# A change to a kernel

A Trainium2 kernel in raw Bass. Each change is traced through the code before it is run; then its result is given, and at the end why.

## The inputs

From the reference program:

~~~python
D_MODEL = 1024
BATCH = 1
SEQ = 256
DEPTH = 2
DEC_BATCH = 1
DEC_SEQ = 256
PAST_LEN = 128
GLA_HEADS = 4
GLA_DK = 64
GLA_DV = 128
GLA_KW = GLA_HEADS * GLA_DK
GLA_WIDTH = GLA_HEADS * GLA_DV
GLA_GATE_RANK = 16
GLA_GATE_TEMP = 16.0
GLA_CHUNK = 64
HY_WIDTH = D_MODEL - GLA_WIDTH
HY_ORDER = 2
HY_DIRS = 2
HY_SHORT = 3
HY_BANDS = 8
HY_EMB = 1 + 2 * HY_BANDS
HY_FFN = 64
HY_N_FILT = HY_ORDER * HY_DIRS * HY_WIDTH
HY_FAST_DECAY = 0.3
HY_SLOW_DECAY = 1.5
HY_DECAY_TARGET = 1e-2
D_FF = -(-8 * D_MODEL // (3 * 256)) * 256
NORM_EPS = 1e-6
IN_SIZES = (GLA_KW, GLA_KW, GLA_WIDTH, GLA_WIDTH, 2 * GLA_GATE_RANK, (HY_ORDER + 1) * HY_WIDTH)
IN_WIDTH = sum(IN_SIZES)
kernel_name = "hybrid_gla_hyena_encoder"
_drawn_inputs = setup_inputs
def setup_inputs(seed: int = 0) -> dict:
    key = jax.random.key(seed)
    keys = jax.random.split(key, 26)
    def nrm(i, shape, scale):
        return scale * jax.random.normal(keys[i], shape, jnp.float32)
    L = DEPTH
    return {
        'x_prompt': nrm(0, (BATCH, SEQ, D_MODEL), 1.0),
        'x_sample': nrm(1, (DEC_BATCH, DEC_SEQ, D_MODEL), 1.0),
        'norm_mix': 1.0 + nrm(2, (L, D_MODEL), 0.02),
        'w_in': nrm(3, (L, D_MODEL, IN_WIDTH), D_MODEL ** -0.5),
        'gla_wg_f': nrm(4, (L, GLA_GATE_RANK, GLA_KW), GLA_GATE_RANK ** -0.5),
        'gla_bg_f': nrm(5, (L, GLA_KW), 0.1),
        'gla_wg_b': nrm(6, (L, GLA_GATE_RANK, GLA_KW), GLA_GATE_RANK ** -0.5),
        'gla_bg_b': nrm(7, (L, GLA_KW), 0.1),
        'gla_norm': 1.0 + nrm(8, (L, GLA_DV), 0.02),
        'hy_conv_w': nrm(9, (L, HY_SHORT, (HY_ORDER + 1) * HY_WIDTH), 0.5),
        'hy_conv_b': nrm(10, (L, (HY_ORDER + 1) * HY_WIDTH), 0.02),
        'hy_w1': nrm(11, (L, HY_EMB, HY_FFN), HY_EMB ** -0.5),
        'hy_b1': nrm(12, (L, HY_FFN), 0.1),
        'hy_freq1': 1.0 + nrm(13, (L, HY_FFN), 0.02),
        'hy_w2': nrm(14, (L, HY_FFN, HY_FFN), HY_FFN ** -0.5),
        'hy_b2': nrm(15, (L, HY_FFN), 0.1),
        'hy_freq2': 1.0 + nrm(16, (L, HY_FFN), 0.02),
        'hy_w3': nrm(17, (L, HY_FFN, HY_N_FILT), 0.01),
        'hy_skip': nrm(18, (L, HY_ORDER, HY_WIDTH), 0.1),
        'hy_norm': 1.0 + nrm(19, (L, HY_WIDTH), 0.02),
        'w_out': nrm(20, (L, D_MODEL, D_MODEL), D_MODEL ** -0.5),
        'norm_ffn': 1.0 + nrm(21, (L, D_MODEL), 0.02),
        'w_gate': nrm(22, (L, D_MODEL, D_FF), D_MODEL ** -0.5),
        'w_up': nrm(23, (L, D_MODEL, D_FF), D_MODEL ** -0.5),
        'w_down': nrm(24, (L, D_FF, D_MODEL), D_FF ** -0.5),
        'norm_final': 1.0 + nrm(25, (D_MODEL,), 0.02),
    }
def setup_inputs(seed=0):
    import zlib
    import numpy as np
    out = dict(_drawn_inputs(seed))
    spreads = {}
    factors = {'gla_bg_f': 3.488,
     'gla_bg_b': 3.5,
     'gla_norm': 5.228,
     'hy_freq1': 3.156,
     'hy_freq2': 2.682,
     'hy_norm': 2.991,
     'norm_ffn': 2.913,
     'norm_final': 2.812}
    for name, (base, spread) in spreads.items():
        noise = np.random.default_rng([zlib.crc32(name.encode()), seed]).standard_normal(out[name].shape)
        drawn = base * np.exp(spread * noise) if base else spread * noise
        out[name] = jnp.asarray(drawn.astype(out[name].dtype))
    for name, factor in factors.items():
        out[name] = (out[name] * factor).astype(out[name].dtype)
    return out
~~~

## The kernel

This version passes the check below. Parts that the changes do not touch are left out, as marked.

~~~python
import math
from contextlib import ExitStack
import numpy as np
import concourse.bass as bass
from concourse import mybir
F32 = mybir.dt.float32
F32R = mybir.dt.float32r
U8 = mybir.dt.uint8
ALU = mybir.AluOpType
ACT = mybir.ActivationFunctionType
P = 128
D_MODEL, SEQ, NSEQ, DEPTH = 1024, 256, 2, 2
TOK = SEQ * NSEQ
HEADS, DK, DV, RANK, TEMP = 4, 64, 128, 16, 16.0
HY, ORDERS = 512, 2
EMB, FFN_HY = 17, 64
# ... lines 17 to 21 left out
TT = TOK // P
# ... lines 23 to 38 left out
START_BANKS = ((0, 1), (2, 3), (6, 7), (4, 5))
FREE_BANKS = (0, 1, 6, 7)
# ... lines 41 to 50 stand in the diff
B_AT = {(13, 0): 0, (14, 1): 1, (17, 1): 2, (18, 0): 3, (20, 0): 4, (20, 1): 5, (22, 1): 6, (23, 0): 7}
W3_AT = {(5, 0): (0, 0), (5, 1): (0, 1), (7, 1): (1, 0), (8, 0): (1, 1)}
# ... lines 53 to 72 left out
K_DFT = K_FEAT + SEQ
K_INV = K_DFT + 4 * 2 * P
K_WIN = K_INV + 4 * SEQ
# ... lines 76 to 84 left out
PLACE = {g: i for i, g in enumerate(RINGED)}
class Signal:
    def __init__(self, sem, per_layer):
        self.sem, self.per_layer = sem, per_layer
    def at(self, L, n):
        return L * self.per_layer + n
class Steps:
    def __init__(self, sem):
        self.sem, self.n = sem, 0
    def next(self):
        self.n += 1
        return self.n
def build(nc, x_d, units_d, par_d, cst_d, mask_d, gain_d, y_d):
    with ExitStack() as ctx:
        base = (nc.sbuf_base + 63) // 64 * 64
        place = [base]
        def sb(name, cols, dt=F32, at=None):
            size = cols * (1 if dt == U8 else 4)
            off = at
            if at is None:
                off = place[0]
                place[0] += (size + 31) // 32 * 32
            return nc.alloc_sbuf_tensor_at(name, [P, cols], dt, offset=off)
        def sem(name):
            return ctx.enter_context(nc.semaphore(name))
        x = sb("x", TT * D_MODEL)[:, :].rearrange("p (t d) -> p t d", t=TT)
        h_hi = sb("h_hi", KT * TOK, F32R)[:, :].rearrange("p (k t) -> p k t", k=KT)
        h_lo = sb("h_lo", KT * TOK, F32R)[:, :].rearrange("p (k t) -> p k t", k=KT)
        w_raw = sb("w_raw", RAW * 1024)[:, :].rearrange("p (r c) -> p r c", r=RAW)
# ... lines 114 to 120 stand in the diff
        gain_at = place[0]
        gain = sb("gain", D_MODEL)
# ... lines 123 to 125 left out
        oss = sb("oss", HEADS * TT)
        u_tok = sb("u_tok", 2 * HY, at=xs_at)[:, :].rearrange("p (t c) -> p t c", t=2)
        prod = sb("prod", 2 * HY, at=xs_at + 8 * HY)[:, :].rearrange("p (r c) -> p r c", r=2)
        sq = sb("sq", 2 * D_MODEL, at=xs_at)[:, :].rearrange("p (s c t) -> p s c t", s=NSEQ, c=CT)
        sg = sb("sg", 2 * TOK, at=xs_at)[:, :].rearrange("p (r t) -> p r t", r=2)
        hid = sb("hid", 2 * TOK, at=xs_at + 8 * TOK)[:, :].rearrange("p (r t) -> p r t", r=2)
        mix = place[0]
        g12 = sb("g12", 2 * HEADS * TOK)
        g1 = g12[:, 0:HEADS * TOK].rearrange("p (h t) -> p h t", h=HEADS)
        g2 = g12[:, HEADS * TOK:2 * HEADS * TOK].rearrange("p (h t) -> p h t", h=HEADS)
        w_aside = sb("w_aside", 4 * 1024, F32R, at=mix)[:, :].rearrange("p (r v c) -> p r v c", r=2, v=2)
        cum_at = place[0]
        cum = sb("cum", HEADS * TOK)[:, :].rearrange("p (h t) -> p h t", h=HEADS)
        bt = sb("bt", HEADS * TOK)[:, :].rearrange("p (h t) -> p h t", h=HEADS)
# ... lines 140 to 146 stand in the diff
        kf = sb("kf", ORDERS * COMPS * HY)[:, :].rearrange("p (o f c) -> p o f c", o=ORDERS, f=COMPS)
        u_at = place[0]
        u = sb("u", 12 * TOK)[:, :].rearrange("p (c t) -> p c t", c=12)
# ... lines 150 to 152 left out
        hid_hi = sb("hid_hi", FT * TOK, F32R, at=mix)[:, :].rearrange("p (f t) -> p f t", f=FT)
        hid_lo = sb("hid_lo", FT * TOK, F32R, at=mix + 4 * FT * TOK)[:, :].rearrange("p (f t) -> p f t", f=FT)
        net_at = u_at + 8 * 4 * TOK
        assert mix + 8 * FT * TOK <= net_at
        ab = [t.rearrange("p (t k) c -> p t k c", t=2) for t in (spec, u[:, 8:12])]
        arg = sb("arg", SEQ, at=net_at)
        turn = sb("turn", SEQ, at=net_at + 4 * SEQ)
        hid1 = sb("hid1", SEQ, at=net_at + 8 * SEQ)
        hid_a = sb("hid_a", SEQ, at=gain_at)
        hid_b = sb("hid_b", SEQ, at=gain_at + 4 * SEQ)
        glr_t = sb("glr_t", TOK, at=ring_at + 16 * TOK)
        zlog = u[:, 0:HEADS]
        zneg = v_tok.rearrange("p h t c -> p h (t c)")
        silu_r = kf[:, 0]
        rstd = kf[:, 1, 0]
        mg_hi = sb("mg_hi", HEADS * TOK, F32R, at=cum_at)[:, :].rearrange("p (k t) -> p k t", k=HEADS)
        mg_lo = sb("mg_lo", HEADS * TOK, F32R, at=cum_at + 4 * HEADS * TOK)[:, :].rearrange("p (k t) -> p k t", k=HEADS)
# ... lines 170 to 176 stand in the diff
        feat = cst[0:EMB, K_FEAT:K_FEAT + SEQ]
        skip_sel = cst[:, K_ID + SKIP_ROW:K_ID + SKIP_ROW + P]
# ... lines 179 to 181 left out
        ps = ctx.enter_context(nc.psum_tensor("ps", [P, 8, TOK], F32))
# ... lines 183 to 211 left out
        hy_rms = Signal(sem("s_hy_rms"), 1)
        osq = Signal(sem("s_osq"), 4)
# ... lines 214 to 219 stand in the diff
        ahi = Signal(sem("s_ahi"), 8)
        alo = Signal(sem("s_alo"), 8)
# ... lines 222 to 233 left out
        zmin = Signal(sem("s_zmin"), 4)
# ... lines 235 to 242 left out
        xld = Signal(sem("s_xld"), 32)
        pair = Signal(sem("s_pair"), 16)
        cross = Signal(sem("s_cross"), 4)
        big = Signal(sem("s_big"), 4)
        put = Signal(sem("s_put"), 40)
# ... lines 248 to 250 left out
        op_ = Signal(sem("s_op"), 4)
        oc = Signal(sem("s_oc"), 4)
# ... lines 253 to 262 left out
        hlo = Signal(sem("s_hlo"), FT)
        dve = Steps(sem("s_dve"))
# ... lines 265 to 275 stand in the diff
            return t.rearrange("p (n e s) -> p n e s", e=2, s=s)
        def half(n):
            return slice(HALF * n, HALF * n + HALF)
        def tok(tt):
            return slice(P * tt, P * tt + P)
        block = ctx.enter_context(nc.Block())
        @block.sync
        def _(sp):
# ... lines 284 to 292 left out
            for L in range(DEPTH):
                for n in range(UNITS):
# ... lines 295 to 297 left out
                    if L == 0 and n == 1:
                        sp.dma_start(mask_f, mask_d).then_inc(s_mask, 16)
# ... lines 300 to 317 left out
        def _(act):
            def hi_unit(g):
# ... lines 320 to 327 left out
                else:
                    act.wait_ge(pair.sem, pair.at(g // UNITS, 16))
                nc.scalar.activation(w_tile(g, 0), w_raw[:, g % RAW], ACT.Copy).then_inc(s_hi, 1)
# ... lines 331 to 340 left out
            def x_root(b, tt):
                act.wait_ge(xpre.sem, xpre.at(b, tt + 1))
                act.wait_ge(xsq.sem, xsq.at(b, 2 * tt + 2))
                nc.scalar.activation(rs[:, tt:tt + 1], ss[:, 2 * tt + 1:2 * tt + 2], ACT.Sqrt,
                                     bias=rs[:, TT + tt:TT + tt + 1], scale=1.0 / D_MODEL).then_inc(xrt.sem, 1)
            def x_round(b, tt):
                for n in range(2):
                    act.wait_ge(xt.sem, xt.at(b, 2 * tt + n + 1))
                    nc.scalar.activation(h_hi[:, 4 * n:4 * n + 4, tok(tt)],
                                         ps[:, norm_banks(b)[tt][n], :].rearrange("p (k t) -> p k t", k=4),
                                         ACT.Copy).then_inc(xhi.sem, 1)
# ... lines 352 to 372 left out
            def round_tile(L, n):
                act.wait_ge(normed.sem, normed.at(L, n + 1))
                dst, src = (mg_hi[:, n], silu_r[:, n]) if n < HEADS else (mh_hi[:, n - HEADS], u[:, 8 + n - HEADS])
                nc.scalar.activation(dst, src, ACT.Copy).then_inc(ahi.sem, 1)
            def sine_of(L, n, dst, rows):
                act.wait_ge(turned.sem, turned.at(L, n + 1))
                nc.scalar.activation(dst[0:rows, :], arg[0:rows, :], ACT.Sin).then_inc(sine.sem, 1)
# ... lines 380 to 384 left out
            def gate_logs(L):
# ... lines 386 to 389 left out
                for h in range(HEADS):
                    act.wait_ge(zabs.sem, zabs.at(L, h + 1))
                    a = acs.next()
                    nc.scalar.activation(zlog[:, h], zlog[:, h], ACT.Exp, scale=-1.0).then_inc(acs.sem, 1)
                for h in range(HEADS):
                    act.wait_ge(acs.sem, a - (HEADS - 1 - h))
                    nc.scalar.activation(zlog[:, h], zlog[:, h], ACT.Ln, bias=1.0).then_inc(zln.sem, 1)
            def shift_sums(L, h):
                act.wait_ge(scan.sem, scan.at(L, h + 1))
                b, c = (t[:, h].rearrange("p (s t) -> p s t", s=NSEQ) for t in (bt, cum))
                nc.scalar.activation(b[0:DK], c[0:DK], ACT.Copy)
                nc.scalar.activation(b[DK:P, :, 1:SEQ], c[DK:P, :, 0:SEQ - 1], ACT.Copy).then_inc(btd.sem, 1)
            def evacuate(L, t):
# ... lines 403 to 407 left out
                if kind == "glr":
                    nc.scalar.activation(glr_t[:, :], b, ACT.Copy).then_inc(glrt.sem, 1)
                elif kind == "v":
                    nc.scalar.activation(u[:, 8 + i], b, ACT.Copy).then_inc(evac.sem, 1)
# ... lines 412 to 415 left out
                else:
                    c = BRANCH[kind] + i
                    if kind == "hv":
                        act.wait_ge(scan.sem, scan.at(L, HEADS))
                    if kind == "x2":
# ... lines 421 to 458 stand in the diff
                act.wait_ge(vtp.sem, vtp.at(L, h + 1))
                if h == 0:
                    act.wait_ge(scan.sem, scan.at(L, HEADS))
                nc.scalar.activation(v_tok[:, h].rearrange("p t c -> p (t c)"), ps[:, 6 + h % 2, :],
# ... lines 463 to 471 stand in the diff
                    nc.scalar.activation(u_tok[:, t], ps[:, 6 + t, :], ACT.Copy).then_inc(utc.sem, 1)
            def hyena_square(L, s):
# ... lines 474 to 479 left out
                nc.scalar.activation(sq[:, s], u[:, 8:12, SEQ * s:SEQ * s + SEQ], ACT.Square).then_inc(sqd.sem, 1)
            norm(0, 0)
            for L in range(DEPTH):
# ... lines 483 to 490 stand in the diff
                        v_copy(L, V_AT[slot - 1, 1])
                    if (slot - 1, 1) in T_AT:
                        turn_copy(L, T_AT[slot - 1, 1])
                    for h in range(HEADS):
                        if slot == 4 * h + 5:
# ... lines 496 to 507 stand in the diff
                        round_tile(L, 0)
# ... lines 509 to 544 left out
                for f in range(FT):
# ... lines 546 to 553 left out
                    nc.scalar.activation(hid_hi[:, f], hid[:, f % 2], ACT.Copy).then_inc(hhi.sem, 1)
# ... lines 555 to 569 left out
        def _(pool):
# ... lines 571 to 583 left out
            def exponents(L, slot):
                hp = step_at(slot - 3)
# ... lines 586 to 590 left out
                for l in STEPS[p]:
                    s, n = LEVELS[l], lvl(h, l)
                    if n >= FACT:
                        old_h, old_l = divmod(n - FACT, len(LEVELS))
                        pool.wait_ge(pair.sem, pair.at(L, 4 * old_h + STEP_OF[old_l] + 1))
# ... lines 596 to 639 left out
        def _(v):
# ... lines 641 to 646 left out
            def x_mean(b, tt):
                v.wait_ge(xsq.sem, xsq.at(b, 2 * tt + 1))
                nc.vector.tensor_scalar(rs[:, TT + tt:TT + tt + 1], ss[:, 2 * tt:2 * tt + 1], 1.0 / D_MODEL, EPS,
                                        ALU.mult, ALU.add).then_inc(xpre.sem, 1)
# ... lines 651 to 662 left out
            def x_diagonal(b, tt):
                v.wait_ge(xrt.sem, xrt.at(b, tt + 1))
                a = dve.next()
                nc.vector.reciprocal(rs[:, tt:tt + 1], rs[:, tt:tt + 1]).then_inc(dve.sem, 1)
                v.wait_ge(dve.sem, a)
                nc.vector.tensor_scalar(diag[:, tt % 2], ident, rs[:, tt:tt + 1], None, ALU.mult).then_inc(xdg.sem, 1)
            def x_scale(b, tt):
                v.wait_ge(xrt.sem, xrt.at(b, tt + 1))
                a = dve.next()
                nc.vector.reciprocal(rs[:, tt:tt + 1], rs[:, tt:tt + 1]).then_inc(dve.sem, 1)
# ... lines 673 to 675 left out
                for n in range(2):
                    nc.vector.scalar_tensor_tensor(out=x[:, tt, half(n)], in0=x[:, tt, half(n)],
                                                   scalar=rs[:, tt:tt + 1], in1=gain[:, half(n)], op0=ALU.mult,
                                                   op1=ALU.mult).then_inc(xsd.sem, 1)
# ... lines 680 to 707 left out
            def reduce_turn(L, n, rows, bank, b, f):
# ... lines 709 to 714 left out
                nc.vector.tensor_scalar(t, ps[0:rows, bank, 0:SEQ], par[0:rows, b:b + 1], par[0:rows, f:f + 1],
                                        ALU.add, ALU.mult).then_inc(dve.sem, 1)
# ... lines 717 to 719 left out
                nc.vector.tensor_scalar(k, t, 1.0 / (2 * math.pi), magic, ALU.mult, ALU.add).then_inc(dve.sem, 1)
# ... lines 721 to 738 left out
            def window(L, o, t):
                for k in range(2):
                    n = 2 * t + k
                    v.wait_ge(abp.sem, abp.at(L, 4 * o + n + 1))
                    nc.vector.tensor_tensor(ab[o][:, t, k], ps[:, w3_bank(L, n), :], win[:, t], ALU.mult)\
                        .then_inc(abw.sem, 1)
            def gate_parts(L):
                for h in range(HEADS):
                    v.wait_ge(zabs.sem, zabs.at(L, h + 1))
                    nc.vector.tensor_scalar(zneg[:, h], ps[:, 2 + h, :], par[:, C_BG + h:C_BG + h + 1], 0.0,
                                            ALU.add, ALU.min).then_inc(zmin.sem, 1)
                nc.vector.memset(bt.rearrange("p h (s t) -> p (h s) t", s=NSEQ)[DK:P, :, 0:1], 0.0)
            def evacuate(L, t):
# ... lines 752 to 754 left out
                scale, fwd, bwd = (DK ** -0.5, g2, g1) if kind == "q" else (1.0, g1, g2)
                for n in range(2):
                    h = 2 * i + n
                    rows = slice(DK * n, DK * n + DK)
                    nc.vector.tensor_scalar(fwd[0:DK, h], b[rows], scale, None, ALU.mult)
                    last = nc.vector.tensor_scalar(bwd[DK:P, h], b[rows], scale, None, ALU.mult)
                last.then_inc(qk.sem, 1)
            def gate_sums(L, h):
                v.wait_ge(zln.sem, zln.at(L, h + 1))
                v.wait_ge(zmin.sem, zmin.at(L, h + 1))
                for s in range(NSEQ):
                    cols = slice(SEQ * s, SEQ * s + SEQ)
                    last = nc.vector.tensor_tensor_scan(cum[:, h, cols], zneg[:, h, cols], zlog[:, h, cols],
                                                        0.0, ALU.add, ALU.subtract)
                last.then_inc(scan.sem, 1)
            def scaled(L, slot):
                hp = step_at(slot - 4)
                if not hp:
                    return
                h, p = hp
                if p == 0:
                    v.wait_ge(qk.sem, qk.at(L, 3 + h // 2))
# ... lines 777 to 802 stand in the diff
                kind, i = KINDS[t]
                if kind not in BRANCH:
                    return
                c = BRANCH[kind] + i
                b = ps[:, t % 2, :].rearrange("p (s t) -> p s t", s=NSEQ)
                v.wait_ge(mid.sem, mid.at(L, CONVS[t]))
                a = dve.next()
                nc.vector.scalar_tensor_tensor(out=u_seq[:, c, :, 1:SEQ], in0=b[:, :, 0:SEQ - 1],
                                               scalar=par[:, C_CW + c:C_CW + c + 1], in1=u_seq[:, c, :, 1:SEQ],
                                               op0=ALU.mult, op1=ALU.add).then_inc(dve.sem, 1)
                v.wait_ge(dve.sem, a)
                nc.vector.scalar_tensor_tensor(out=u_seq[:, c, :, 0:SEQ - 1], in0=b[:, :, 1:SEQ],
                                               scalar=par[:, C_CW + 24 + c:C_CW + 25 + c],
                                               in1=u_seq[:, c, :, 0:SEQ - 1],
                                               op0=ALU.mult, op1=ALU.add).then_inc(conv.sem, 1)
            def products(L, n):
# ... lines 819 to 824 left out
                nc.vector.tensor_tensor(spec[:, 2 * d], ur, kr, ALU.mult)
                nc.vector.tensor_tensor(prod[:, 0], ui, ki, ALU.mult)
                nc.vector.tensor_tensor(prod[:, 1], ur, ki, ALU.mult)
                nc.vector.tensor_tensor(spec[:, 2 * d + 1], ui, kr, ALU.mult).then_inc(prd.sem, 1)
            def gating(L, n):
# ... lines 830 to 832 left out
                z = u[:, 4 * (o + 1) + 2 * b:4 * (o + 1) + 2 * b + 2, SEQ * s:SEQ * s + SEQ]
                nc.vector.tensor_tensor(z, ps[:, 6 + b, :].rearrange("p (c t) -> p c t", c=2), z, ALU.mult)\
# ... lines 835 to 841 stand in the diff
                v.wait_ge(evac.sem, evac.at(L, EVACS[U_OUT - HEADS + h]))
                nc.vector.scalar_tensor_tensor(out=silu_r[:, h], in0=ps[:, 2 + h, :], scalar=par[:, C_GN:C_GN + 1],
                                               in1=silu_r[:, h], op0=ALU.mult, op1=ALU.mult).then_inc(normed.sem, 1)
            norm(0)
            v.wait_ge(s_mask, 16)
            nc.vector.tensor_copy(mask.rearrange("p l d c -> p (l d c)"), mask_f).then_inc(s_pre0, 1)
            v.wait_ge(s_pre0, 1)
            v.wait_ge(s_par, 16)
            for L in range(DEPTH):
                for slot in range(U_OUT):
# ... lines 852 to 858 left out
                        products(L, D_AT[slot - 1, 1])
                    if slot:
# ... lines 861 to 868 stand in the diff
                        gate_sums(L, 0)
                    if KINDS[slot][0] in ("q", "k"):
# ... lines 871 to 882 left out
                    if slot == 21:
                        v.wait_ge(osum.sem, osum.at(L, HEADS))
                        nc.vector.tensor_scalar(oss[:, :], oss[:, :], 1.0 / DV, EPS, ALU.mult, ALU.add)\
# ... lines 886 to 899 stand in the diff
                        o_gate(L, 2)
                    if (slot, 0) in D_AT:
# ... lines 902 to 906 left out
                nc.vector.tensor_scalar(rstd, ps[:, 6, :], 1.0 / HY, EPS, ALU.mult, ALU.add).then_inc(hy_ms.sem, 1)
                v.wait_ge(hy_ms.sem, hy_ms.at(L, 1))
                nc.vector.reciprocal(rstd, rstd).then_inc(hy_inv.sem, 1)
                v.wait_ge(hy_rms.sem, hy_rms.at(L, 1))
                for c in range(CT):
                    nc.vector.scalar_tensor_tensor(out=u[:, 8 + c], in0=u[:, 8 + c],
                                                   scalar=par[:, C_HN + c:C_HN + c + 1], in1=rstd,
                                                   op0=ALU.mult, op1=ALU.mult).then_inc(normed.sem, 1)
                norm(2 * L + 1)
                for f in range(FT):
# ... lines 917 to 920 left out
                    nc.vector.tensor_tensor(hid[:, f % 2], ps[:, 3 + 2 * (f % 2), :], sg[:, f % 2], ALU.mult)\
# ... lines 922 to 941 left out
        def _(pe):
# ... lines 943 to 947 left out
            def rows(banks, g, act_hi, act_lo, start, stop):
# ... lines 949 to 955 left out
            def first_unit(b, g, bank, n):
                pe.wait_ge(s_lo, g + 1)
                cols = slice(SEQ * n, SEQ * n + SEQ)
# ... lines 959 to 1018 left out
            def level_step(L, h, p):
                pe.wait_ge(xld.sem, xld.at(L, lvl(h, STEPS[p][-1]) + 1))
                ways = [slice(DK * way, DK * way + DK) for way in range(2)]
                if p == 0:
                    if h == 0:
                        pe.wait_ge(zmin.sem, zmin.at(L, HEADS))
                    else:
                        pe.wait_ge(put.sem, put.at(L, 10 * h))
                    xl = ring[:, lvl(h, 0) % FACT]
                    for q in range(NSEQ):
# ... lines 1029 to 1072 stand in the diff
                pe.wait_ge(evac.sem, evac.at(L, EVACS[t]))
                if h == 0:
# ... lines 1075 to 1082 left out
            def attend(L, h):
                pe.wait_ge(nearc.sem, nearc.at(L, h + 1))
                pe.wait_ge(cross.sem, cross.at(L, h + 1))
                pe.wait_ge(vtc.sem, vtc.at(L, h + 1))
# ... lines 1087 to 1093 stand in the diff
            def turn_o(L, h):
                pe.wait_ge(osc.sem, osc.at(L, h + 1))
                for n in range(TT):
                    last = nc.tensor.transpose(ps[:, 2 + h, P * n:P * n + P], v_tok[:, h, n], ident)
                last.then_inc(otp.sem, 1)
            def turn_tokens(L, i):
# ... lines 1100 to 1109 left out
                for t in range(2):
                    for c in range(CT):
                        last = nc.tensor.transpose(ps[:, 6 + t, P * c:P * c + P],
                                                   u[:, 4 * o + c, SEQ * s + P * t:SEQ * s + P * t + P], ident)
# ... lines 1114 to 1127 left out
            def back(L, n):
# ... lines 1129 to 1134 left out
                for c in range(2):
                    for f in range(COMPS):
                        last = nc.tensor.matmul(ps[:, 6 + b, SEQ * c:SEQ * c + SEQ],
# ... lines 1138 to 1140 left out
            def sum_square(L, s):
                pe.wait_ge(sqd.sem, sqd.at(L, s + 1))
                pe.wait_ge(gated.sem, gated.at(L, 7))
                for c in range(CT):
                    last = nc.tensor.matmul(ps[:, 6, SEQ * s:SEQ * s + SEQ], ones[:, :], sq[:, s, c],
                                            start=c == 0, stop=c == CT - 1)
# ... lines 1147 to 1158 stand in the diff
                elif slot == 1:
                    low_rank_gates(L)
# ... lines 1161 to 1185 left out
            for L in range(DEPTH):
# ... lines 1187 to 1285 left out
                for tt in range(TT):
                    for f in range(FT - GROUP, FT):
# ... lines 1288 to 1291 left out
                        last = rows(DOWN_BANKS[tt], g, hid_hi[:, f, tok(tt)], hid_lo[:, f, tok(tt)], False,
# ... lines 1293 to 1303 left out
def constants():
    t = np.arange(SEQ)
    n = 2 * SEQ
    def angle(f):
        return np.pi * ((t[:, None] * (2 * f[None, :] + 1)) % (2 * n)) / n
    f = np.arange(P)
    dft = np.stack([np.cos(angle(f)), -np.sin(angle(f)), np.cos(angle(f + P)), -np.sin(angle(f + P))])
# ... lines 1311 to 1313 left out
    pos = np.linspace(0.0, 1.0, SEQ, dtype=np.float32)
    w = (np.float32(2.0 * math.pi / SEQ) * np.arange(SEQ, dtype=np.float32))[:, None]
    bands = np.linspace(1e-4, 7.0, 8, dtype=np.float32)
    feats = np.concatenate([pos[:, None], np.cos(bands * w), -np.sin(bands * w)], axis=-1)
    slow, fast = math.log(1e-2) / 1.5, math.log(1e-2) / 0.3
    deltas = np.abs(np.linspace(slow, fast, HY, dtype=np.float32))
    win = np.exp(-pos[:, None] * deltas).reshape(2, P, HY).transpose(1, 0, 2).reshape(P, -1)
# ... lines 1321 to 1328 stand in the diff
        masks[:, l, 1] = same & (j // s % 2 == 1) & (i // s % 2 == 0)
    return cst, masks.reshape(P, -1)
def columns(v):
    return v.reshape(-1, P).T
def pack_units(a, L):
    def tiles(w):
        return w.reshape(KT, P, -1, P).transpose(2, 1, 0, 3).reshape(-1, P, KT * P)
    w_in = a["w_in"][L]
    first = {"q": 0, "k": 256, "v": 512, "r": 1024, "hv": 1568, "x1": 2080, "x2": 2592}
    cols = [np.tile(w_in[:, 1536:1568], (1, 4)) if kind == "glr" else w_in[:, first[kind] + P * i:first[kind] + P * i + P]
            for kind, i in KINDS]
    gate, up = tiles(a["w_gate"][L]), tiles(a["w_up"][L])
    return np.concatenate([
        tiles(np.concatenate(cols, axis=1)), a["w_out"][L].reshape(KT, P, D_MODEL),
        np.stack([gate, up], axis=1).reshape(-1, P, KT * P), a["w_down"][L].reshape(FT, P, D_MODEL),
    ])
def pack_par(a, L):
    par = np.zeros((P, N_PAR), np.float32)
# ... lines 1347 to 1350 left out
    for h in range(HEADS):
        k = slice(DK * h, DK * h + DK)
# ... lines 1353 to 1359 left out
    for d in range(2):
        rows = slice(FFN_HY * d, FFN_HY * (d + 1))
        par[rows, C_B2] = a["hy_b2"][L]
# ... lines 1363 to 1368 left out
def kernel(**inputs):
# ... lines 1370 to 1373 left out
    cst, masks = constants()
# ... lines 1375 to 1391 left out
~~~

## The check

Each version is built for the chip and then run in the instruction-level simulator with its race detector on. The run must end, and the outputs must be finite and agree with the reference within bounds. A version can fail by a data race, a semaphore race, a deadlock, NaN or inf, wrong values, a read of memory that it has not written, or a refusal by the build. The simulator fills memory that was never written with NaN and refuses most reads of bytes that still belong to an earlier tile. The race detector takes semaphore waits and drains, with what follows from them, as order. Queue order serves between TensorE's matmuls and transposes, except in the row-tile case below; on another engine it does not order a compute instruction's write after an earlier compute instruction's read, whatever the distance. It also counts as data races, when nothing orders them, two engines on one PSUM bank and 32-partition quadrant, reads included; two matmuls from different row tiles of one tiling mode into one bank and quadrant; and two Pool instructions in which different Q7 cores both read or both write the same 16 partitions, the cores being counted from each operand's start partition. A wait on an engine's compute instruction covers its earlier compute instructions. Most reads of SBUF or PSUM bytes last written under another tensor's name are refused, padding included.

## Change 1, to the kernel above

~~~diff
--- before.py
+++ after.py
@@ -41,10 +41,12 @@
 LEVELS = (128, 64, 32, 16, 8, 4, 2, 1)
 MASKED = (16, 8, 4, 2, 1)
 BLOCK = 64
-STEPS = ((0,), (1, 2, 3), (4, 5), (6, 7))
-STEP_OF = (0, 1, 1, 1, 2, 2, 3, 3)
+NEAR = 2 * MASKED[0]
+STEPS = ((0,), (1, 2), (3, 4, 5), (6, 7))
+STEP_OF = (0, 1, 1, 2, 2, 2, 3, 3)
+PUTS = (0, 0, 0, 6)
 FACT = 6
-LA, LC = 2, 4
+LA, FB = 2, 4
 V_AT = {(7, 0): 0, (11, 1): 1, (16, 0): 2, (17, 0): 3}
 T_AT = {(10, 0): 0, (12, 0): 1, (16, 1): 2, (19, 1): 3}
 D_AT = {(10, 1): 0, (11, 0): 1, (15, 0): 2, (15, 1): 3, (18, 1): 4, (19, 0): 5, (21, 0): 6, (21, 1): 7}
@@ -114,7 +116,7 @@
         w_hi = sb("w_hi", RING * 1024, F32R)[:, :].rearrange("p (r c) -> p r c", r=RING)
         w_lo = sb("w_lo", RING * 1024, F32R)[:, :].rearrange("p (r c) -> p r c", r=RING)
         cst = sb("cst", N_CST)
-        mask = sb("mask", 2 * len(MASKED) * BLOCK, U8)[:, :].rearrange("p (l d c) -> p l d c", l=len(MASKED), d=2)
+        mask = sb("mask", 2 * len(MASKED) * NEAR, U8)[:, :].rearrange("p (l d c) -> p l d c", l=len(MASKED), d=2)
         par = sb("par", N_PAR)
         xs_at = place[0]
         xs = sb("xs", 2 * D_MODEL)[:, :].rearrange("p (r d) -> p r d", r=2)
@@ -140,7 +142,7 @@
         ring_at = place[0]
         ring = sb("ring", FACT * TOK)[:, :].rearrange("p (r t) -> p r t", r=FACT)
         amat = sb("amat", 4 * SEQ)[:, :].rearrange("p (k s j i) -> p k s j i", k=2, s=NSEQ, j=2)
-        near = sb("near", TT * BLOCK)[:, :].rearrange("p (n c) -> p n c", n=TT)
+        near = sb("near", TT * NEAR)[:, :].rearrange("p (n c) -> p n c", n=TT)
         vt_at = place[0]
         v_tok = sb("v_tok", HEADS * TOK)[:, :].rearrange("p (h t c) -> p h t c", h=HEADS, t=TT)
         kf_at = place[0]
@@ -170,7 +172,7 @@
         mh_hi = sb("mh_hi", CT * TOK, F32R, at=ring_at)[:, :].rearrange("p (k t) -> p k t", k=CT)
         mh_lo = sb("mh_lo", CT * TOK, F32R, at=ring_at + 4 * CT * TOK)[:, :].rearrange("p (k t) -> p k t", k=CT)
         assert ring_at + 8 * CT * TOK <= vt_at
-        mask_f = sb("mask_f", 2 * len(MASKED) * BLOCK, at=vt_at)[:, :]
+        mask_f = sb("mask_f", 2 * len(MASKED) * NEAR, at=vt_at)[:, :]
         diag = sb("diag", 2 * P, at=vt_at + 12 * TOK)[:, :].rearrange("p (r t) -> p r t", r=2)
         u_seq = u.rearrange("p c (s t) -> p c s t", s=NSEQ)
         ident = cst[:, K_ID:K_ID + P]
@@ -214,6 +216,7 @@
         osum = Signal(sem("s_osum"), 4)
         o_ms = Signal(sem("s_o_ms"), 1)
         o_rms = Signal(sem("s_o_rms"), 1)
+        o_inv = Signal(sem("s_o_inv"), 1)
         osc = Signal(sem("s_osc"), 4)
         otp = Signal(sem("s_otp"), 4)
         normed = Signal(sem("s_normed"), 8)
@@ -265,11 +268,13 @@
         acs = Steps(sem("s_acs"))
         def lvl(h, l):
             return h * len(LEVELS) + l
-        def level_bank(l):
-            return LA if l in STEPS[2] else LC
         def level_cols(l):
-            n = int(l == STEPS[STEP_OF[l]][-1] and l > 3)
-            return slice(SEQ * n, SEQ * n + SEQ)
+            at = TT * NEAR * (l - STEPS[STEP_OF[l]][0])
+            return slice(at, at + TT * NEAR)
+        def pairs(h, s):
+            first = g1[:, h]
+            return bass.AP(first.tensor, first.offset,
+                           [list(first.ap[0]), [2 * s, TOK // (2 * s)], [HEADS * TOK + s, 2], [1, s]])
         def step_at(n):
             return divmod(n, len(STEPS)) if 0 <= n < HEADS * len(STEPS) else None
         def split(t, s):
@@ -421,38 +426,44 @@
                         act.wait_ge(vtp.sem, vtp.at(L, HEADS))
                     nc.scalar.activation(u[:, c], b, ACT.Identity, bias=par[:, C_CB + c:C_CB + c + 1],
                                          scale=par[:, C_CW + 12 + c:C_CW + 13 + c]).then_inc(mid.sem, 1)
-            def factors(L, slot):
+            def factors(L, slot, late):
                 hp = step_at(slot - 4)
                 if hp:
-                    for l in STEPS[hp[1]]:
+                    for l in STEPS[hp[1]][2:] if late else STEPS[hp[1]][:2]:
                         n = lvl(hp[0], l)
                         act.wait_ge(expo.sem, expo.at(L, n + 1))
-                        nc.scalar.activation(ring[:, n % FACT], ring[:, n % FACT], ACT.Exp,
+                        if n < 2:
+                            act.wait_ge(zmin.sem, zmin.at(L, HEADS))
+                        else:
+                            act.wait_ge(xld.sem, xld.at(L, n - 1))
+                        nc.scalar.activation(ps[:, FB + n % 2, :], ring[:, n % FACT], ACT.Exp,
                                              scale=1.0 / TEMP).then_inc(fact.sem, 1)
             def cross_level(L, h):
                 act.wait_ge(pair.sem, pair.at(L, 4 * h + 1))
                 if h:
                     act.wait_ge(op_.sem, op_.at(L, h))
-                nc.scalar.activation(amat[:, 1, :, 0], ps[:, LC, 0:SEQ].rearrange("p (s i) -> p s i", s=NSEQ), ACT.Copy)
-                nc.scalar.activation(amat[:, 1, :, 1], ps[:, LC + 1, 0:SEQ].rearrange("p (s i) -> p s i", s=NSEQ),
+                nc.scalar.activation(amat[:, 1, :, 0], ps[:, LA, 0:SEQ].rearrange("p (s i) -> p s i", s=NSEQ), ACT.Copy)
+                nc.scalar.activation(amat[:, 1, :, 1], ps[:, LA + 1, 0:SEQ].rearrange("p (s i) -> p s i", s=NSEQ),
                                      ACT.Copy).then_inc(cross.sem, 1)
             def big_levels(L, h):
                 act.wait_ge(pair.sem, pair.at(L, 4 * h + 2))
-                a = acs.next()
                 tiles = amat[:, 0].rearrange("p s j i -> p (s j) i")
-                forward, backward = (ps[:, LA + way, :].rearrange("p (l n c) -> p l n c", l=2, n=TT) for way in range(2))
-                nc.scalar.activation(near, forward[:, 0], ACT.Copy).then_inc(acs.sem, 1)
-                nc.scalar.activation(tiles[0:BLOCK, :, BLOCK:P], forward[0:BLOCK, 1], ACT.Copy)
-                nc.scalar.activation(tiles[BLOCK:P, :, 0:BLOCK], backward[BLOCK:P, 1], ACT.Copy)
-                act.wait_ge(acs.sem, a)
-                for rows in (slice(32, 64), slice(96, P)):
-                    last = nc.scalar.activation(near[rows, :, 0:32], backward[rows, 0, :, 0:32], ACT.Copy)
+                ways = [ps[:, LA + way, :] for way in range(2)]
+                nc.scalar.activation(near, ways[0][:, 0:TT * NEAR].rearrange("p (n c) -> p n c", n=TT), ACT.Copy)
+                for way in range(2):
+                    j, i = BLOCK * way, BLOCK * (1 - way)
+                    wide = ways[way][:, SEQ:2 * SEQ].rearrange("p (n c) -> p n c", n=TT)
+                    nc.scalar.activation(tiles[j:j + BLOCK, :, i:i + BLOCK], wide[j:j + BLOCK], ACT.Copy)
+                    for m in (0, BLOCK):
+                        j, i = m + NEAR * way, m + NEAR * (1 - way)
+                        narrow = ways[way][:, TT * NEAR:SEQ].rearrange("p (n c) -> p n c", n=TT)
+                        last = nc.scalar.activation(tiles[j:j + NEAR, :, i:i + NEAR], narrow[j:j + NEAR], ACT.Copy)
                 last.then_inc(big.sem, 1)
             def near_copy(L, h):
                 act.wait_ge(put.sem, put.at(L, 10 * h + 10))
                 tiles = amat[:, 0].rearrange("p s j i -> p (s j) i")
-                for e in range(2):
-                    rows = slice(BLOCK * e, BLOCK * e + BLOCK)
+                for e in range(0, P, NEAR):
+                    rows = slice(e, e + NEAR)
                     last = nc.scalar.activation(tiles[rows, :, rows], near[rows], ACT.Copy)
                 last.then_inc(nearc.sem, 1)
             def v_copy(L, h):
@@ -463,9 +474,11 @@
                                      ACT.Copy).then_inc(vtc.sem, 1)
             def o_copy(L, h):
                 act.wait_ge(op_.sem, op_.at(L, h + 1))
-                nc.scalar.activation(v_tok[:, h].rearrange("p t c -> p (t c)"), ps[:, LA, :], ACT.Copy)\
-                    .then_inc(oc.sem, 1)
-                nc.scalar.activation(ps[:, LA, :], ps[:, LA, :], ACT.Square).then_inc(osq.sem, 1)
+                if h + 1 < HEADS:
+                    act.wait_ge(pair.sem, pair.at(L, 4 * h + 5))
+                o = ps[:, LA:LA + 2, SEQ:2 * SEQ]
+                nc.scalar.activation(v_tok[:, h].rearrange("p (b t) c -> p b (t c)", b=2), o, ACT.Copy).then_inc(oc.sem, 1)
+                nc.scalar.activation(o, o, ACT.Square).then_inc(osq.sem, 1)
             def turn_copy(L, i):
                 for t in range(2):
                     act.wait_ge(utp.sem, utp.at(L, 2 * i + t + 1))
@@ -483,8 +496,9 @@
                 for slot in range(U_OUT):
                     if L == 0 and (slot - 1, 1) in S_AT[L]:
                         filter_copy(L, *S_AT[L][slot - 1, 1])
-                    factors(L, slot)
+                    factors(L, slot, False)
                     hi_unit(L * UNITS + slot + 2)
+                    factors(L, slot, True)
                     if L == 0 and slot == 1:
                         sine_of(L, 0, hid1, FFN_HY)
                     if (slot - 1, 1) in V_AT:
@@ -496,12 +510,19 @@
                             cross_level(L, h)
                         if slot == 4 * h + 6:
                             big_levels(L, h)
+                    for h in range(HEADS):
                         if slot == 4 * h + 9:
                             o_copy(L, h)
                     if slot == 21:
                         act.wait_ge(o_ms.sem, o_ms.at(L, 1))
                         nc.scalar.activation(oss[:, :], oss[:, :], ACT.Sqrt).then_inc(o_rms.sem, 1)
                     if slot == 22:
+                        act.wait_ge(o_inv.sem, o_inv.at(L, 1))
+                        for h in range(HEADS):
+                            for n in range(TT):
+                                k = TT * h + n
+                                last = nc.scalar.activation(v_tok[:, h, n], v_tok[:, h, n], ACT.Copy, scale=oss[:, k:k + 1])
+                            last.then_inc(osc.sem, 1)
                         hyena_square(L, 0)
                     if slot == 24:
                         hyena_square(L, 1)
@@ -777,26 +798,24 @@
                 for l in STEPS[p]:
                     s, n = LEVELS[l], lvl(h, l)
                     v.wait_ge(fact.sem, fact.at(L, n + 1))
-                    f = split(ring[:, n % FACT], s)
-                    nc.vector.tensor_tensor(f[:, :, 0], split(g1[:, h], s)[:, :, 0], f[:, :, 0], ALU.mult)
-                    nc.vector.tensor_tensor(f[:, :, 1], split(g2[:, h], s)[:, :, 1], f[:, :, 1], ALU.mult)\
-                        .then_inc(xld.sem, 1)
+                    nc.vector.tensor_tensor(split(ring[:, n % FACT], s), pairs(h, s), split(ps[:, FB + n % 2, :], s),
+                                            ALU.mult).then_inc(xld.sem, 1)
             def put_levels(L, slot):
                 hp = step_at(slot - 5)
-                if not hp or hp[1] == 0:
+                if not hp or hp[1] < 2:
                     return
                 h, p = hp
                 v.wait_ge(pair.sem, pair.at(L, 4 * h + p + 1))
-                if p == 1:
+                if p == 2:
                     v.wait_ge(big.sem, big.at(L, h + 1))
-                done = 10 * h + (0, 0, 2, 6)[p]
-                for l in (3,) if p == 1 else STEPS[p]:
+                done = 10 * h + PUTS[p]
+                for l in STEPS[p]:
                     for way in range(2):
                         if done:
                             v.wait_ge(put.sem, put.at(L, done))
                         nc.vector.copy_predicated(
-                            near, mask[:, l - 3, way].unsqueeze(1).to_broadcast([P, TT, BLOCK]),
-                            ps[:, level_bank(l) + way, level_cols(l)].rearrange("p (n c) -> p n c", n=TT))\
+                            near, mask[:, l - 3, way].unsqueeze(1).to_broadcast([P, TT, NEAR]),
+                            ps[:, LA + way, level_cols(l)].rearrange("p (n c) -> p n c", n=TT))\
                             .then_inc(put.sem, 1)
                         done += 1
             def short_conv(L, t):
@@ -835,7 +854,8 @@
                     .then_inc(gated.sem, 1)
             def o_sum(L, h):
                 v.wait_ge(osq.sem, osq.at(L, h + 1))
-                nc.vector.tensor_reduce(oss[:, TT * h:TT * h + TT], ps[:, LA, :].rearrange("p (t c) -> p t c", t=TT),
+                nc.vector.tensor_reduce(oss[:, TT * h:TT * h + TT].rearrange("p (b t) -> p b t", b=2),
+                                        ps[:, LA:LA + 2, SEQ:2 * SEQ].rearrange("p b (t c) -> p b t c", t=2),
                                         mybir.AxisListType.X, ALU.add).then_inc(osum.sem, 1)
             def o_gate(L, h):
                 v.wait_ge(otp.sem, otp.at(L, h + 1))
@@ -861,8 +881,8 @@
                         short_conv(L, slot - 1)
                     if (slot - 1, 1) in B_AT:
                         gating(L, B_AT[slot - 1, 1])
+                    put_levels(L, slot)
                     scaled(L, slot)
-                    put_levels(L, slot)
                     if slot == 1:
                         gate_parts(L)
                     if slot == 2:
@@ -886,14 +906,7 @@
                             .then_inc(o_ms.sem, 1)
                     if slot == 22:
                         v.wait_ge(o_rms.sem, o_rms.at(L, 1))
-                        a = dve.next()
-                        nc.vector.reciprocal(oss[:, :], oss[:, :]).then_inc(dve.sem, 1)
-                        v.wait_ge(dve.sem, a)
-                        for h in range(HEADS):
-                            nc.vector.tensor_tensor(
-                                v_tok[:, h], v_tok[:, h],
-                                oss[:, TT * h:TT * h + TT].unsqueeze(2).to_broadcast([P, TT, DV]),
-                                ALU.mult).then_inc(osc.sem, 1)
+                        nc.vector.reciprocal(oss[:, :], oss[:, :]).then_inc(o_inv.sem, 1)
                     if slot == 24:
                         o_gate(L, 0)
                         o_gate(L, 1)
@@ -1029,44 +1042,43 @@
                         low, up = slice(SEQ * q, SEQ * q + P), slice(SEQ * q + P, SEQ * q + SEQ)
                         for way, rows in enumerate(ways):
                             j, i = (low, up) if way == 0 else (up, low)
-                            last = nc.tensor.matmul(ps[:, LC + way, P * q:P * q + P], xl[rows, j], xl[rows, i],
+                            last = nc.tensor.matmul(ps[:, LA + way, P * q:P * q + P], xl[rows, j], xl[rows, i],
                                                     start=True, stop=True)
                     last.then_inc(pair.sem, 1)
                     return
                 if p == 1:
                     if h:
                         pe.wait_ge(osum.sem, osum.at(L, h))
+                    pe.wait_ge(cross.sem, cross.at(L, h + 1))
                     for n in range(TT):
-                        for e in range(2):
-                            cols = slice(P * n + BLOCK * e, P * n + BLOCK * e + BLOCK)
-                            nc.tensor.matmul(ps[BLOCK * e:BLOCK * e + BLOCK, LA, BLOCK * n:BLOCK * n + BLOCK],
-                                             g1[:, h, cols], g2[:, h, cols], start=True, stop=True)
-                    for l in (1, 2):
+                        for e in range(0, P, NEAR):
+                            cols = slice(P * n + e, P * n + e + NEAR)
+                            nc.tensor.matmul(ps[e:e + NEAR, LA, NEAR * n:NEAR * n + NEAR], g1[:, h, cols], g2[:, h, cols],
+                                             start=True, stop=True)
+                    for l in STEPS[p]:
                         s, xl = LEVELS[l], ring[:, lvl(h, l) % FACT]
                         for n in range(TT):
                             for m in range(P // (2 * s)):
                                 low, up = P * n + 2 * s * m, P * n + 2 * s * m + s
+                                col = SEQ + s * n if l == 1 else TT * NEAR + s * n
                                 for way, rows in enumerate(ways):
                                     j, i = (low, up) if way == 0 else (up, low)
-                                    col = BLOCK * n + (SEQ if l == 1 else i % BLOCK)
-                                    nc.tensor.matmul(ps[j % P:j % P + s, LA + way, col:col + s], xl[rows, j:j + s],
-                                                     xl[rows, i:i + s], start=True, stop=True)
-                    pe.wait_ge(cross.sem, cross.at(L, h + 1))
+                                    last = nc.tensor.matmul(ps[j % P:j % P + s, LA + way, col:col + s],
+                                                            xl[rows, j:j + s], xl[rows, i:i + s], start=True, stop=True)
                 else:
                     if p == 2:
                         pe.wait_ge(big.sem, big.at(L, h + 1))
                     else:
-                        pe.wait_ge(put.sem, put.at(L, 10 * h + 2))
-                for l in (3,) if p == 1 else STEPS[p]:
-                    xl = ring[:, lvl(h, l) % FACT]
-                    for n in range(TT):
-                        for e in range(2):
-                            cols = slice(P * n + BLOCK * e, P * n + BLOCK * e + BLOCK)
-                            at = level_cols(l).start + BLOCK * n
-                            for way, rows in enumerate(ways):
-                                last = nc.tensor.matmul(
-                                    ps[BLOCK * e:BLOCK * e + BLOCK, level_bank(l) + way, at:at + BLOCK],
-                                    xl[rows, cols], xl[rows, cols], start=True, stop=True)
+                        pe.wait_ge(put.sem, put.at(L, 10 * h + PUTS[p]))
+                    for l in STEPS[p]:
+                        xl = ring[:, lvl(h, l) % FACT]
+                        for n in range(TT):
+                            for e in range(0, P, NEAR):
+                                cols = slice(P * n + e, P * n + e + NEAR)
+                                at = level_cols(l).start + NEAR * n
+                                for way, rows in enumerate(ways):
+                                    last = nc.tensor.matmul(ps[e:e + NEAR, LA + way, at:at + NEAR], xl[rows, cols],
+                                                            xl[rows, cols], start=True, stop=True)
                 last.then_inc(pair.sem, 1)
             def turn_v(L, h):
                 t = KINDS.index(("v", h))
@@ -1087,7 +1099,7 @@
                 for s in range(NSEQ):
                     for i in range(2):
                         for j in range(2):
-                            last = nc.tensor.matmul(ps[:, LA, P * (2 * s + i):P * (2 * s + i) + P],
+                            last = nc.tensor.matmul(ps[:, LA + s, SEQ + P * i:SEQ + P * i + P],
                                                     amat[:, int(i != j), s, j], v_tok[:, h, 2 * s + j],
                                                     start=j == 0, stop=j == 1)
                 last.then_inc(op_.sem, 1)
@@ -1147,12 +1159,12 @@
                 last.then_inc(stat.sem, 1)
             def side(L, slot, at):
                 if at == 1:
+                    for h in range(HEADS):
+                        if slot == 4 * h + 8:
+                            attend(L, h)
                     hp = step_at(slot - 4)
                     if hp:
                         level_step(L, *hp)
-                    for h in range(HEADS):
-                        if slot == 4 * h + 8:
-                            attend(L, h)
                     if slot == 22:
                         turn_o(L, 0)
                         turn_o(L, 1)
@@ -1321,8 +1333,8 @@
     mid = np.zeros((P, SEQ))
     mid[:EMB] = feats.T
     cst = np.concatenate([np.eye(P, P + P // 2), mid, dft, back, win], axis=1).astype(np.float32)
-    masks = np.zeros((P, len(MASKED), 2, BLOCK), np.float32)
-    j, i = np.meshgrid(np.arange(P) % BLOCK, np.arange(BLOCK), indexing="ij")
+    masks = np.zeros((P, len(MASKED), 2, NEAR), np.float32)
+    j, i = np.meshgrid(np.arange(P) % NEAR, np.arange(NEAR), indexing="ij")
     for l, s in enumerate(MASKED):
         same = j // (2 * s) == i // (2 * s)
         masks[:, l, 0] = same & (j // s % 2 == 0) & (i // s % 2 == 1)
~~~

### Trace

1. Hunks in order.
- Constants: STEPS regrouped, NEAR = 32, PUTS added, banks LA = 2 and FB = 4.
- mask, near and mask_f shrink to NEAR columns.
- New semaphore `o_inv`.
- `level_cols` becomes 128-column spans; `pairs` is a hand-built AP over g12.
- ACT: `factors` writes PSUM banks 4/5 and splits early/late; cross and o copies move to banks 2/3; slot 22 scales v_tok by oss.
- DVE: `scaled` becomes one multiply; `put_levels` serves p = 2, 3 and moves before `scaled`; `o_sum` is two-bank; only the reciprocal stays at slot 22.
- PE: steps, `attend` columns, and `attend` before `level_step`.
- Host masks use 32-blocks.

2. Space under aliases. Does `assert mix + 8 * FT * TOK <= net_at` survive a smaller near? D_FF is 2816, so FT = 22 and the left side is mix + 90112. From mix: g12 16384, cum and bt 16384, ring 12288, amat 4096, near 512, v_tok 8192, kf 16384 (COMPS = 4, as the four spec/DFT components imply), sum 74240. net_at adds 16384: 90624. It holds by 512 bytes. `ring_at + 8 * CT * TOK <= vt_at` is 16384 against 16896. mask_f takes 1280 bytes, below diag at 6144. The allocation of mask_d is left out.

3. `pairs(h, s)`: element (n, e, c) sits at h·512 + 2sn + e(2048 + s) + c. For e = 0 that is g1; for e = 1 it is g2 at column 2sn + s + c. With s = 128, n has 2 trips; with s = 1, 256. Both match `split`. The tensor stays g12, so the bytes carry the right name. One input is SBUF and one is PSUM, and the pattern has three free dimensions, which fits the 3-D patterns the Trainium skill gives tensor_tensor if partitions are counted apart, as its SBUF page describes an operand.

4. Factor banks. Can ACT overwrite bank FB + n%2 before DVE has read it? For n ≥ 2 it waits `xld.at(L, n - 1)`, meaning levels 0..n-2 are done: n = 2 waits 1, n = 31 waits 30. For n < 2 it waits `zmin` 4, after DVE read banks 2..5. ACT's own gate reads come before its `zabs` waits; the Abs line itself is left out. ACT on bank 4 and DVE on bank 5 never share a bank. Next in those banks is `turn_o` 2 and 3, behind `osc`, which follows `o_inv`, issued on DVE after every `xld`.

5. ring. DVE writes ring[n%6] after waiting `fact`, which covers ACT's read. Pool refills behind `pair.at(L, 4 * old_h + STEP_OF[old_l] + 1)`. Level 6 needs step 0 of its head and level 7 needs step 1 (PE slot 4h+5), while Pool does step 3 in slot 4h+6. Head h levels 3, 4, 5 need head h-1 levels 5, 6, 7, giving pair 4h at most. No cycle.

6. Early/late split, slot 4h+6 (levels 3, 4, 5). Level 3 waits xld 8h+2, level 4 waits 8h+3, both from slot 4h+5. Level 5 waits 8h+4, which is level 3 in DVE's current slot. DVE does level 3 once fact 3 arrives, and ACT has issued facts 3 and 4 before `hi_unit`. Could `hi_unit` then need PE beyond this step? The removed code already had PE's p = 2 wait `big`, issued after the same `hi_unit`, so passing that call could not depend on this PE step. At slot 18, `gating` 2 before `scaled` needs PE of slot 17 only. No cycle appears.

7. PE step 1 columns. Near products use bank 2, columns 32n, at partitions 0, 32, 64, 96: columns 0..127. Level 2 uses 128 + 32n: 128..255. Level 1 uses 256 + 64n: 256..511. Disjoint. Level 2, m = 1, way 1: j = 96, i = 64 in the tile; `big_levels` copies narrow[96:128] to columns 64..95. Level 1, way 0: rows 0..63 to columns 64..127. Both are right, and the old `acs` wait disappears with the overlapping near writes it ordered.

8. Row tiles. Way 0 (row 0) always writes bank 2 and way 1 (row 64) bank 3. Near and `attend` use all 128 rows, another tiling mode. `attend` into bank 3 followed by way 1 of step 0 touches columns 256+ and then 0..255, so no byte is shared and the modes differ. Accumulation pairs in `attend` finish before the next `start=True`, so the bit clearing in the skill's PSUM page costs nothing.

9. Banks 2/3 between engines, head h to h+1. `attend(h)` waits `nearc`, hence put 10h+10. Step (h+1, 0) follows on PE. ACT `cross_level(h+1)` and `o_copy(h)` both wait pair 4h+5, so PE is out. `o_sum(h)` waits `osq`, behind both ACT accesses. Step (h+1, 1) waits `osum` h+1 and `cross` h+2. `big_levels` waits its pair, PE p = 2 waits `big`, DVE waits pair and `big`, and p = 3 waits put 10h+6. No two engines meet. For h = 3 no later step exists and the pair wait is skipped.

10. `o_copy` reads o with Copy and then Square writes it, both on ACT. Is that write after read unordered? The removed lines had exactly this pair on `ps[:, LA, :]` with no wait between, in a version stated to pass. That is evidence rather than a closing wait, so a small risk stays. Neither the two-bank shape nor the new pair wait alters the relation.

11. Puts. p = 2 performs 6, p = 3 performs 4, matching PUTS[3] = 6 and 10 per head. `level_cols` gives 0, 128, 256 and then 0, 128. Masks of sizes 16..1 in 32-blocks cover every off-diagonal entry; the diagonal comes from the near product. `near_copy` writes four diagonal blocks, `big_levels` the rest, so amat[:, 0] is complete. Near is reused by head h+1 only after pair 4h+6, behind `attend(h)` and so `nearc`.

12. Output scale. `attend` puts tile 2s+i in bank LA+s, columns 256 + 128i; `o_copy` and `o_sum` use the same order, so oss[:, 4h+n] fits v_tok[:, h, n]. ACT reads v_tok after `o_inv`, whose DVE chain waited `osq` 4 and so covers every `o_copy`. PE waits `osc`, incremented once per head. DVE's reciprocal at slot 22 needs only ACT's slot-21 sqrt. A `[P, 1]` scale is an allowed ACTIVATE operand.

13. `attend` before `level_step` at slot 12: `attend(1)` needs put 20 from DVE's work there, and `near_copy`, whose call is left out. Both were already needed by the same `side` call. `scaled(2, 0)` needs no PE result of that slot, so the order stays acyclic.

14. Weighing: no fault was reached. The riskiest new access is ACT's write of banks 4/5 beside DVE's reads, closed by `act.wait_ge(xld.sem, xld.at(L, n - 1))`. Residual risk lies in step 10, the omitted call sites and operand legality. The forecast is a pass.

Verdict before the run: it passes the check (chance of passing: 82 in 100).

### Result

The version passed the check.

## Why change 1 passed

A near version failed with a data race:

~~~text
PsumBankConflict: PSUM bank conflict (core 0): DVE READ(ps) and the earlier Activation READ(ps) both use PSUM bank 2, partitions 0-31, and nothing orders them: the earlier instruction is Activation instruction #93 and engine DVE is only synchronized with Activation instructions through #92.
Prior Instruction I-724 : ACT Activation wait:S[s_op]>=1 out=[dt.float32@amat_74_set+512:[[1024, 128], [256, 2], [1, 128]]] in=[dt.float32@ps_set+1024:[[4096, 128], [1, 256]], 0, 1, 0] func=ActivationFunctionType.Copy 
[cut]
~~~

From that version to this one:

~~~diff
--- before.py
+++ after.py
@@ -511,4 +511,5 @@
                         if slot == 4 * h + 6:
                             big_levels(L, h)
+                    for h in range(HEADS):
                         if slot == 4 * h + 9:
                             o_copy(L, h)
~~~

The easiest place to break is bank 2 at slot `4 * h + 9`, where `o_copy(L, h)` and `cross_level(L, h + 1)` both fall due on ACT. `o_sum` waits only for `osq`, and a wait covers the ACT instructions issued before the one that increments it. The second `for h in range(HEADS):` before `if slot == 4 * h + 9` issues both copies of `cross_level` first, so `osq` covers them.

In the near version one loop ran all three tests. At slot 9, trip h = 0 issued `o_copy(L, 0)` and trip h = 1 then issued `cross_level(L, 1)`. The named ACT instruction waits `S[s_op]>=1` and copies 256 columns of bank 2 to `amat`, which fits that `cross_level`. The DVE read is likely `o_sum(L, 0)`. ACT instruction #92 is likely the Square that increments `osq`, with the copy as #93, just past what DVE had waited for.

`o_sum` reads columns 256 to 511 and the copy reads 0 to 255, so no byte is shared. The deciding rule is one bank and quadrant for two engines, reads included. The check and the message state it, and the Trainium skill's "PSUM — Partial Sum Buffer" page reports the same collision on trn2.

The trace in hindsight. The forecast was right. Step 9 decided it: "`o_sum(h)` waits `osq`, behind both ACT accesses" is the true order, but the loop split that creates it is neither quoted there nor listed in step 1. Step 14 ranks banks 4/5 as the riskiest access, and the near run shows how easily bank 2 breaks. The recounted 90624 against 90112 bytes, the `xld` waits, pair counts, put counts and column ranges agree with the code. The pass settles for the checker step 10's doubt about Copy followed by Square, and step 3's about the operand shape. Steps 2, 4 and 13 rested partly on left-out lines: `COMPS`, the Abs line, and the `near_copy` call.

To carry over. When a change puts two results in one PSUM bank, list every ACT access to that bank in the slot in issue order, loop trips included. Check that the semaphore the other engine waits for is incremented after the last of them, or that ACT waits for that engine's access before the later ones, even where columns are disjoint and both sides only read.
